# A change to a kernel

A Trainium2 kernel in Tile for eight cores. Each change is traced through the code before it is run; then its result is given, and at the end why.

## The inputs

From the reference program:

~~~python
D_MODEL = 1024
BATCH = 1
SEQ = 2048
DEPTH = 1
CTX_LEN = 256
GRID_W = 64
MIX_W = 2 * D_MODEL
SSD_W = MIX_W // 2
HY_W = MIX_W - SSD_W
SSD_HEADDIM = 64
SSD_HEADS = SSD_W // SSD_HEADDIM
SSD_GROUPS = 2
SSD_STATE = 128
SSD_CONV = 3
CHUNK = 128
HY_CONV = 3
HY_EMB = 33
HY_BANDS = (HY_EMB - 1) // 2
HY_FILT_W = 64
HY_TARGET = 1e-2
HY_FAST_PCT = 0.3
HY_SLOW_PCT = 1.5
HY_MIN_DECAY = math.log(HY_TARGET) / HY_SLOW_PCT
HY_MAX_DECAY = math.log(HY_TARGET) / HY_FAST_PCT
EPS = 1e-6
XBC_W = SSD_W + 2 * SSD_GROUPS * SSD_STATE
COL_ZS = 0
COL_XBC = COL_ZS + SSD_W
COL_DT = COL_XBC + XBC_W
COL_ZH = COL_DT + 2 * SSD_HEADS
COL_HY = COL_ZH + HY_W
IN_W = COL_HY + 3 * HY_W
kernel_name = 'hymba_ssd_hyena_prefix_dit'
~~~

The reference program's inputs, by name, type and shape, before any split over the cores:

~~~text
x: bfloat16 [1, 2048, 1024]
c: bfloat16 [1, 1024]
ctx: bfloat16 [1, 256, 1024]
c_ctx: bfloat16 [1024]
norm_w: bfloat16 [1, 1024]
ada_w: bfloat16 [1, 1024, 3072]
ada_b: bfloat16 [1, 3072]
w_in: bfloat16 [1, 1024, 6688]
ssd_conv_w: bfloat16 [1, 3, 1536]
ssd_conv_b: bfloat16 [1, 1536]
dt_bias: bfloat16 [1, 2, 16]
a_log: bfloat16 [1, 2, 16]
d_skip: bfloat16 [1, 2, 16]
hy_conv_w: bfloat16 [1, 3, 3072]
hy_conv_b: bfloat16 [1, 3072]
filt_w1: bfloat16 [1, 33, 64]
filt_b1: bfloat16 [1, 64]
filt_w2: bfloat16 [1, 64, 64]
filt_b2: bfloat16 [1, 64]
filt_w3: bfloat16 [1, 64, 64]
filt_b3: bfloat16 [1, 64]
filt_w4: bfloat16 [1, 64, 2048]
filt_freq: bfloat16 [1, 64]
hy_bias: bfloat16 [1, 1024]
gnorm_w: bfloat16 [1, 2048]
w_out: bfloat16 [1, 2048, 1024]
final_norm_w: bfloat16 [1024]
~~~

## The kernel

This version passes the check below. Parts that the changes do not touch are left out, as marked.

~~~python
import math
import numpy as np
import concourse.bass as bass
from concourse import mybir
import concourse.tile as tile
from concourse.libnrt import CoreAddress, logical_to_physical_core_id, get_dma_mask_from_physical
BF = mybir.dt.bfloat16
F32 = mybir.dt.float32
AF = mybir.ActivationFunctionType
OP = mybir.AluOpType
ALL = [list(range(8))]
EPS = 1e-6
W8 = ("core_a", "core_b", "hbm")
C_ZS, C_XBC, C_DT, C_ZH, C_HY = 0, 1024, 2560, 2592, 3616
def input_shard_spec():
    return {
        "x": (None, W8, None),
        "ctx": (None, W8, None),
        "ada_w": (None, None, W8),
        "ada_b": (None, W8),
        "dt_bias": (None, None, W8),
        "a_log": (None, None, W8),
        "d_skip": (None, None, W8),
        "hy_bias": (None, W8),
    }
def fft_consts():
# ... lines 27 to 29 left out
    kk = np.arange(32)
# ... lines 31 to 49 left out
    R = np.zeros((128, 64))
    I = np.zeros((128, 64))
# ... lines 52 to 70 left out
    G = np.zeros((2, 64, 2, 32))
    for m in range(2):
        G[m, :, m, :] = G1.reshape(64, 32)
    return (F1.reshape(128, 256), Mu.reshape(128, -1), Mi.reshape(128, -1),
            sp.reshape(128, -1), G.reshape(128, 64))
def perm_positions():
    j, m, n1 = np.meshgrid(np.arange(16), np.arange(4), np.arange(32), indexing="ij")
    return (64 * n1 + 4 * j + m).reshape(-1)
def kernel(tc, ins, outs):
    nc = tc.nc
    out = outs[0]
    V, A, P, T = nc.vector, nc.scalar, nc.gpsimd, nc.tensor
# ... lines 83 to 87 left out
    L = 2048
# ... lines 89 to 92 left out
    ph = (f * wv).astype(np.float64)
    feats = np.concatenate([t[:, None], np.cos(ph), -np.sin(ph)], axis=1).astype(np.float32)
    feats_p = np.ascontiguousarray(feats[pos].T)
    negt = np.ascontiguousarray(-t[pos].reshape(16, 128).T)
    deltas = np.abs(np.linspace(math.log(1e-2) / 1.5, math.log(1e-2) / 0.3, 1024, dtype=np.float32))
    k = np.arange(128)
    le = (k[:, None] <= k[None, :]).astype(np.float32)
    ge = (k[:, None] >= k[None, :]).astype(np.float32)
    gt = (k[:, None] > k[None, :]).astype(np.float32)
    lt = (k[:, None] < k[None, :]).astype(np.float32)
    masks = np.concatenate([le, ge, gt, lt, np.eye(128, dtype=np.float32)], axis=1)
    sgn = np.ones((128, 1), np.float32)
    sgn[:64] = -1.0
    d_F1 = nc.inline_tensor(F1.astype(bfn), name="cF1")
    Mu3 = Mu.reshape(128, 32, 128)
    Mu3 = np.concatenate([Mu3, Mu3[:, :, 0:64]], axis=2).reshape(128, -1)
    d_Mu = nc.inline_tensor(Mu3.astype(bfn), name="cMu")
    d_Mi = nc.inline_tensor(Mi.astype(bfn), name="cMi")
    d_sp = nc.inline_tensor(sp.astype(bfn), name="csp")
    d_G = nc.inline_tensor(G.astype(bfn), name="cG")
    d_feat = nc.inline_tensor(feats_p, name="cfeat")
    d_negt = nc.inline_tensor(np.concatenate([negt, sgn], axis=1), name="cnegt")
    d_delta = nc.inline_tensor(deltas.reshape(1, 1024), name="cdelta")
    d_mask = nc.inline_tensor(masks.astype(bfn), name="cmask")
    from contextlib import ExitStack
    with ExitStack() as es:
        cp = es.enter_context(tc.sbuf_pool(name="cp", bufs=1))
        xp = es.enter_context(tc.sbuf_pool(name="xp", bufs=1))
        wk = es.enter_context(tc.sbuf_pool(name="wk", bufs=2))
        pp = es.enter_context(tc.psum_pool(name="pp", bufs=1))
        share = dict(win="A", x0="A", yo1="A", sdf="BC", zz="BC", stt="BC", of0="hpv", of1="BC", yg1="xdt", x1="D", ys="D", o1_0="D",
                     yh="E", o1_1="E", cl="E", cvb="H", y2_1="A", xn="F", u="F", yg0="F", h3g="G", xcg="G", XTu="G", y2_0="G", xs="I", yo0="I",
                     w_bc="xdt", bc_in="hpv", w_dta="xsc", dl="BCc", cnn="junk", xdc="junk", cn="BC", ada_w="hpv", gb="src0", fnw="src1", craw="feat", gath0="H", gath1="cM")
        def sb(shape, dt, name):
            return cp.tile(shape, dt, name=name, tag=share.get(name, name))
        def wt(shape, dt, tag, bufs=2):
            return wk.tile(shape, dt, name=tag, tag=tag, bufs=bufs)
        def ps(tag, shape=(128, 512), dt=F32, bufs=None):
            if tag == "yT":
                return pp.tile(list(shape), dt, name="yT", tag="yT", bufs=2)
            return pp.tile(list(shape), dt, name=tag, tag="ps", bufs=6)
        SY, AC, PO = nc.sync, nc.scalar, nc.gpsimd
        class gated:
            def __init__(self, on):
                self.on = on
            def __enter__(self):
                state["gate"] = self.on
            def __exit__(self, *a):
                state["gate"] = None
        state = {"gate": None}
        sync_dma = SY.dma_start
        def ld(**kw):
            i = sync_dma(**kw)
            if state["gate"] is not None:
                a, b = (getattr(q, "ins", q) for q in (i, state["gate"]))
                tc.add_manual_dep(a, b.name, mybir.DependencyInfo(mybir.DependencyClass.Sync, mybir.DependencyReason.SCHED_ONLY), reason="gate")
            return i
# ... lines 150 to 160 left out
        ident = mk[:, 4, :]
        ngt = sb([128, 17], F32, "ngt")
        dl = sb([128, 128], F32, "dl")
        AC.dma_start(out=cvec[:, 0, :], in_=ins["c"][0].rearrange("(k p) -> p k", p=128))
        SY.dma_start(out=cvec[:, 1, :], in_=ins["c_ctx"][:].rearrange("(k p) -> p k", p=128))
        SY.dma_start(out=ada_w[:], in_=ins["ada_w"][0].rearrange("(k p) c -> p k c", p=128))
        PO.dma_start(out=cl[:], in_=ins["ctx"][0])
        AC.dma_start(out=adab[:], in_=ins["ada_b"][0].rearrange("(i p) -> p i", p=128))
        SY.dma_start(out=xl[:], in_=ins["x"][0].rearrange("(t p) d -> p t d", p=128))
# ... lines 170 to 174 left out
        SY.dma_start(out=mk[:].rearrange("p a b -> p (a b)"), in_=d_mask[:, :])
        SY.dma_start(out=feat[:], in_=d_feat[:, bass.ds(pid * 256, 256)])
        SY.dma_start(out=ngt[:], in_=d_negt[:, :])
        SY.dma_start(out=dl[:], in_=d_delta[0:1, bass.ds(pid * 128, 128)].broadcast_to([128, 128]))
        SY.dma_start(out=nw[:], in_=ins["norm_w"][0].rearrange("(k p) -> p k", p=128))
# ... lines 180 to 184 left out
        alg = sb([128, 2, 2], BF, "alg")
# ... lines 186 to 195 left out
        cM = sb([128, 10240], BF, "cM")
        cMu = cM[:, 0:6144].rearrange("p (a b) -> p a b", a=32)
        cMi = cM[:, 6144:10240].rearrange("p (a b) -> p a b", a=32)
        def ldw(name, col, eng):
            w = cp.tile([128, 8, 128], BF, name=name, tag="w", bufs=4)
            ld(out=w[:], in_=w_in[:, :, bass.ds(pid * 128 + col, 128)])
            return w
        w_dt = sb([128, 8, 2, 2], BF, "w_dt")
        w_dta = sb([128, 8, 32], BF, "w_dta")
        def f32(src, shape, name):
            o = sb(shape, F32, name)
            V.tensor_copy(o[:], src[:])
            return o
        neghalf = sb([128, 2], F32, "neghalf")
        V.memset(neghalf[:], -0.5)
        def rsqrt_mean(dst, ssum, n, np_=128):
            w = ssum.shape[-1]
            V.tensor_scalar(dst, ssum, 1.0 / n, EPS, OP.mult, OP.add)
            P.tensor_tensor(dst, dst, neghalf[0:np_, 0:w], OP.pow)
# ... lines 215 to 226 left out
        xg0 = xp.tile([128, 8, 8, 160], BF, name="xg0", offset=0)
        xg1 = xp.tile([128, 8, 8, 128], BF, name="xg1", offset=20480)
        sc1 = sb([64, 1], F32, "sc1")
        sc2 = sb([64, 3], F32, "sc2")
        MAGIC = 1.5 * 2.0 ** 23
# ... lines 232 to 234 left out
        ENG = mybir.EngineType
        with tc.manual_schedule(engines={ENG.DVE, ENG.Activation}):
            A.activation(svec[:].rearrange("p k i -> p i k"), cvec[:], AF.Silu)
            adps = ps("mm")
# ... lines 239 to 270 left out
            def layer(l):
                zp = ps("mm", (64, 256))
                T.matmul(zp[:], fw1f[:] if l == 0 else fw23f[:, l - 1, :], state["cur"][:], start=True, stop=True)
                yv = wt([64, 256], F32, "t1")
                rv = wt([64, 256], F32, "t2")
                V.tensor_scalar(yv[:], zp[:], sc1[:], sc2[:, l:l + 1], OP.mult, OP.add)
                V.tensor_scalar(rv[:], yv[:], MAGIC, MAGIC, OP.add, OP.subtract)
                V.tensor_tensor(yv[:], yv[:], rv[:], OP.subtract)
                hn = h3 if l == 2 else wt([64, 256], F32, "E")
                A.activation(hn[:], yv[:], AF.Sin, scale=6.283185)
                state["cur"] = hn
# ... lines 282 to 295 left out
            V.scalar_tensor_tensor(asc[:], adv[:, 8:16, :], 1.0, nw[:].unsqueeze(2).broadcast_to([128, 8, 2]), OP.add, OP.mult)
            def modulate(dst, src, kk, eng):
                if eng is V:
                    return V.tensor_scalar(dst, src, asc[:, kk, 0:1], adv[:, kk, 0:1], OP.mult, OP.add)
                return A.activation(dst, src, AF.Identity, scale=asc[:, kk, 0:1], bias=adv[:, kk, 0:1])
# ... lines 301 to 313 left out
        with tc.collective(replica_groups=ALL, shared_outs=[xg0[:], xg1[:], h3g[:]], sems=3) as cc:
            inc = cc.remote_dma_broadcast_einops(xg0[:].rearrange("p r k t -> p r (k t)"), src0[:].rearrange("p k t -> p (k t)"), remote_sem=cc.sems[0], repeat="R p f -> S p R f")
            inc1 = cc.remote_dma_broadcast_einops(xg1[:].rearrange("p r k t -> p r (k t)"), src1[:].rearrange("p k t -> p (k t)"), remote_sem=cc.sems[1], repeat="R p f -> S p R f")
            inc2 = cc.remote_dma_broadcast_einops(h3g[:], h3[:], remote_sem=cc.sems[2], repeat="R p f -> S p R f")
            cc.wait_inc(cc.sems[0], inc, acquire=[xg0[:]])
            cc.wait_inc(cc.sems[1], inc1, acquire=[xg1[:]])
            cc.wait_inc(cc.sems[2], inc2, acquire=[h3g[:]])
# ... lines 321 to 332 left out
        bc_in32 = sb([128, 8, 300], F32, "bc_in")
        bc_in = bc_in32[:].bitcast(BF)
        bc32 = sb([128, 8, 300], F32, "bc")
        bc = bc32[:].bitcast(BF)
        xcg = sb([128, 8, 256], BF, "xcg")
        ones = sb([128, 128], BF, "ones")
# ... lines 339 to 352 left out
        def flat(ap):
            return ap.rearrange("p a b -> p (a b)")
        hold = {}
        def g_bc():
            cvs = []
            cvb = sb([128, 4, 4, 64], F32, "cvb")
            def fin(i):
                A.activation(bc_in[:, 4 * (i % 2), 256 * (i // 2):256 * (i // 2) + 256], flat(cvs[i]), AF.Silu)
            for i in range(4):
                g, isc = i % 2, i // 2
                o = ps("mm", (128, 288))
                for kk in range(8):
                    T.matmul(o[:, 0:160], w_bc[:, kk, 128 * i:128 * i + 128], src0[:, kk, :], start=kk == 0, stop=kk == 7)
                for kk in range(8):
                    T.matmul(o[:, 160:288], w_bc[:, kk, 128 * i:128 * i + 128], src1[:, kk, :], start=kk == 0, stop=kk == 7)
                cv = cvb[:, i]
                cvs.append(cv)
                pv = o[:, 32:288].rearrange("p (r t) -> p r t", t=64)
                A.activation(cv, pv, AF.Identity, bias=bcwf[:, i, 3:4], scale=bcwf[:, i, 1:2])
                V.scalar_tensor_tensor(cv[:, :, 1:64], pv[:, :, 0:63], bcwf[:, i, 0:1], cv[:, :, 1:64], OP.mult, OP.add)
                V.scalar_tensor_tensor(cv[:, :, 0:63], pv[:, :, 1:64], bcwf[:, i, 2:3], cv[:, :, 0:63], OP.mult, OP.add)
                V.tensor_copy(bc_in[:, 4 * g, 512 + 32 * isc:544 + 32 * isc], o[:, 0:32])
                with tc.issue_after(last_src.ins):
                    V.tensor_copy(bc_in[:, 4 * g, 576 + 4 * isc:580 + 4 * isc], bcw[:, i, :])
                for j in range(4 * i, 4 * i + 4):
                    A.activation(win[:, j, :], dl[:], AF.Exp, scale=ngt[:, j:j + 1])
                yield
            od = ps("mm", (128, 2, 32))
            for t2 in range(2):
                for kk in range(8):
                    l = src1[:, kk, :] if t2 else src0[:, kk, 32:160]
                    T.matmul(od[:, t2, :], l, w_dta[:, kk, :], start=kk == 0, stop=kk == 7)
                V.tensor_copy(bc_in32[:, :, 292 + 4 * t2:296 + 4 * t2].rearrange("p s (d h) -> p s d h", d=2),
                              od[:, t2, :].rearrange("p (d s h) -> p s d h", d=2, h=2))
            for i in range(4):
                fin(i)
            xc_i = P.tensor_copy(xcg[:].rearrange("p k (r t) -> p k r t", r=8), xg0[:, :, :, 0:32].rearrange("p r k t -> p k r t"))
            for g in range(2):
                with tc.issue_after(xc_i.ins):
                    hold["last_bc"] = (V if g else P).tensor_copy(bc_in[:, 4 * g + 1:4 * g + 4, 0:584], bc_in[:, 4 * g, 0:584].unsqueeze(1).broadcast_to([128, 3, 584]))
            with tc.collective(replica_groups=ALL, shared_outs=[bc32[:]], sems=1, stream="b") as cc:
                inc = cc.remote_dma_broadcast_einops(bc32[:], bc_in32[:], remote_sem=cc.sems[0], rearrange="R p S f -> S p R f")
                cc.wait_inc(cc.sems[0], inc, acquire=[bc32[:]])
            yield
        def Bc(ch):
            return bc[:, ch // 2, 128 * (ch % 2):128 * (ch % 2) + 128]
        def Cc(ch):
            return bc[:, ch // 2, 256 + 128 * (ch % 2):384 + 128 * (ch % 2)]
        HH = sb([128, 2, 32, 128], BF, "H")
        Hr, Hi = HH[:, 0], HH[:, 1]
        def g_fwd(XT, res):
            As = wt([128, 32, 2, 64], BF, "big8", bufs=2)
            Asv = As[:].rearrange("p b r (j m) -> p j (b r) m", j=16)
            for j2 in range(8):
                o = ps("mm", (128, 2, 256))
                for jj in range(2):
                    T.matmul(o[:, jj, :], XT[:, 2 * j2 + jj, :], cF1[:], start=True, stop=True)
                src = o[:].rearrange("p j (q m) -> p j q m", m=4)
                if j2 % 2:
                    A.activation(Asv[:, 2 * j2:2 * j2 + 2], src, AF.Copy)
                else:
                    V.tensor_copy(Asv[:, 2 * j2:2 * j2 + 2], src)
                if j2 % 2:
                    yield
            A2 = wt([128, 32, 128], BF, "big8", bufs=2)
            for b8 in range(4):
                o = ps("tp", (128, 8, 128), BF)
                for b in range(8):
                    T.transpose(o[:, b, :], As[:, 8 * b8 + b].rearrange("p r n -> p (r n)"), ident)
                V.tensor_copy(A2[:, 8 * b8:8 * b8 + 8, :], o[:])
                yield
            res.append(A2)
        def g_filt():
            sdf = sb([128, 2, 16, 128], BF, "sdf")
            sf, df = sdf[:, 0], sdf[:, 1]
            for j2 in range(8):
                hp = ps("mm", (128, 2, 2, 128))
                for jj in range(2):
                    T.matmul(flat(hp[:, jj]), h3v[:, 2 * j2 + jj, :], flat(fw4sd[:]), start=True, stop=True)
                V.tensor_tensor(sdf[:, :, 2 * j2:2 * j2 + 2, :].rearrange("p u j c -> p j u c"), hp[:],
                                win[:, 2 * j2:2 * j2 + 2, :].unsqueeze(2).broadcast_to([128, 2, 2, 128]), OP.mult)
                if j2 == 0:
                    h0 = ps("mm", (1, 128))
                    T.matmul(h0[:], h3v[:, 0, 0:1], fw4[:, 0, :], start=True, stop=True)
                    V.tensor_tensor(sf[0:1, 0, :], h0[:], skp[:], OP.add)
                    V.tensor_copy(df[0:1, 0, :], h0[:])
                if j2 % 2:
                    yield
            for XT, H, which in ((sf, Hr, 0), (df, Hi, 1)):
                res = []
                yield from g_fwd(XT, res)
                A2 = res[0]
                for b4 in range(8):
                    o = ps("mm", (128, 4, 128))
                    for bb in range(4):
                        b = 4 * b4 + bb
                        if b == 0:
                            T.matmul(o[:, bb, :], csp[:, which, :], A2[:, b, :], start=True, stop=True)
                            continue
                        for hh in range(2):
                            T.matmul(o[64 * hh:64 * hh + 64, bb, :], cMu[:, b, 64 * which:64 * which + 64], A2[:, b, :], start=True, stop=True)
                    if which == 0:
                        V.tensor_copy(H[:, 4 * b4:4 * b4 + 4, :], o[:])
                    else:
                        A.activation(H[:, 4 * b4:4 * b4 + 4, :], o[:], AF.Copy, scale=ngt[:, 16:17])
                    if b4 % 2:
                        yield
        def proj(w, c, rh):
            o = ps("mm", (128, 512))
            for kk in range(8):
                if c == 0:
                    rhs = xg0[:, 4 * rh:4 * rh + 4, kk, 32:160]
                else:
                    rhs = xg1[:, 4 * rh:4 * rh + 4, kk, :]
                T.matmul(o[:], w[:, kk, :], rhs, start=kk == 0, stop=kk == 7)
            return o
        def tview(tl, c, rh):
            return tl[:, 1024 * c + 512 * rh:1024 * c + 512 * rh + 512]
        def g_conv(w, q, fin):
            pend = None
            def conv(c, rh, yb):
                o2 = ps("mm", (128, 8, 64))
                T.matmul(o2[:], dgc[:, q, 1, :], yb[:], start=True, stop=False, skip_group_check=True)
                T.matmul(o2[:, :, 1:64], dgc[:, q, 0, :], yb[:, :, 0:63], start=False, stop=False, skip_group_check=True)
                T.matmul(o2[:, :, 0:63], dgc[:, q, 2, :], yb[:, :, 1:64], start=False, stop=True, skip_group_check=True)
                fin(c, rh, flat(o2[:]))
            for c in range(2):
                for rh in range(2):
                    o = proj(w, c, rh)
                    yb = wt([128, 8, 64], BF, "yb", bufs=3)
                    A.activation(flat(yb[:]), o[:], AF.Copy)
                    if pend:
                        conv(*pend)
# ... lines 486 to 489 left out
        def g_gate(w, dst):
            for c in range(2):
                for rh in range(2):
                    o = proj(w, c, rh)
                    A.activation(tview(dst, c, rh), o[:], AF.Silu)
                    yield
        def tok(tl, ch):
            off = 1024 * (ch % 2) + 128 * (ch // 2)
            return tl[:, off:off + 128]
# ... lines 499 to 502 left out
        cpar = sb([128, 2, 4], F32, "cpar")
        dt = sb([128, 18, 4], F32, "dt")
        dn = sb([128, 18, 4], F32, "dn")
        aneg = sb([128, 4], F32, "aneg")
        abf = sb([128, 18, 4], BF, "abf")
        te = sb([128, 18, 4], F32, "te")
        ee = sb([128, 18, 4], F32, "ee")
        dec = sb([128, 18, 4], F32, "dec")
        eev = ee[:].rearrange("p c (d h) -> p c d h", d=2)
        gwf = sb([128, 2], F32, "gwf")
        dsum = sb([128, 1], F32, "dsum")
        def g_dt():
            with tc.issue_after(hold["last_bc"].ins):
                V.tensor_copy(gwf[:], gw[:])
                V.tensor_tensor(dsum[:], dsk[:, 0:1], dsk[:, 1:2], OP.add)
            yield from g_conv(w_xs, 0, lambda c, rh, o: A.activation(tview(xs, c, rh), o, AF.Silu, bias=scbf[:]))
            dtp = ps("mm", (128, 2, 4))
            for m in range(2):
                for kk in range(8):
                    T.matmul(dtp[:, m, :], xcg[:, kk, 128 * m:128 * m + 128], w_dt[:, kk].rearrange("p d h -> p (d h)"), start=kk == 0, stop=kk == 7)
            bias = dtb[:].rearrange("p d h -> p (d h)")
            V.tensor_tensor(dt[:, 16:18], dtp[:], bias.unsqueeze(1).broadcast_to([128, 2, 4]), OP.add)
            V.tensor_tensor(dt[:, 0:16].rearrange("p (r t) e -> p r t e", t=2), bc32[:, :, 292:300].rearrange("p r (t e) -> p r t e", t=2),
                            bias.unsqueeze(1).unsqueeze(1).broadcast_to([128, 8, 2, 4]), OP.add)
            V.tensor_scalar(dn[:], dt[:], -1.0, None, OP.mult)
            V.tensor_tensor(dn[:], dt[:], dn[:], OP.min)
            o = ps("mm", (128, 256))
            for kk in range(8):
                T.matmul(o[:], w_xs[:, kk, :], xcg[:, kk, :], start=kk == 0, stop=kk == 7)
            V.tensor_copy(craw[:].rearrange("p i (r t) -> p i r t", r=8), bc[:, :, 512:576].rearrange("p r (i t) -> p i r t", i=2))
            V.tensor_copy(cpar[:].rearrange("p i t -> p (i t)"), bc[:, 0, 576:584])
            cvs = []
            for src, w0, w1, w2, b in ((o[:], scwf[:, 0:1], scwf[:, 1:2], scwf[:, 2:3], scbf[:]),
                                       *((craw[:, i, :], cpar[:, i, 0:1], cpar[:, i, 1:2], cpar[:, i, 2:3], cpar[:, i, 3:4]) for i in range(2))):
                cv = wt([128, 256], F32, "cvx", bufs=3)
                A.activation(cv[:], src, AF.Identity, bias=b, scale=w1)
                V.scalar_tensor_tensor(cv[:, 1:256], src[:, 0:255], w0, cv[:, 1:256], OP.mult, OP.add)
                V.scalar_tensor_tensor(cv[:, 0:255], src[:, 1:256], w2, cv[:, 0:255], OP.mult, OP.add)
                cvs.append(cv)
            yield
            for cv, dst in zip(cvs, (xsc[:], BCc[:, 0, :], BCc[:, 1, :])):
                A.activation(dst, cv[:], AF.Silu)
            A.activation(dn[:], dn[:], AF.Exp)
            A.activation(dn[:], dn[:], AF.Ln, bias=1.0)
            A.activation(aneg[:], alg[:].rearrange("p d h -> p (d h)"), AF.Exp)
            V.scalar_tensor_tensor(dt[:], dt[:], 0.0, dn[:], OP.max, OP.add)
            V.scalar_tensor_tensor(abf[:], dt[:], -1.0, aneg[:].unsqueeze(1).broadcast_to([128, 18, 4]), OP.mult, OP.mult)
            yield
            yield
            cum = ps("mm", (128, 5, 72))
            ab2 = abf[:].rearrange("p c e -> p (c e)")
            for i, m in enumerate([mk[:, 2, :], mk[:, 3, :], mk[:, 0, :], mk[:, 1, :], ones[:]]):
                T.matmul(cum[:, i, :], m, ab2, start=True, stop=True)
            cmv = cum[:].rearrange("p i (c d h) -> p i c d h", d=2, h=2)
            tev = te[:].rearrange("p c (d h) -> p c d h", d=2)
            for d in range(2):
                A.activation(tev[:, :, d, :], cmv[:, d, :, d, :], AF.Exp)
                A.activation(eev[:, :, d, :], cmv[:, 2 + d, :, d, :], AF.Exp)
            A.activation(dec[:].rearrange("p c e -> p (c e)"), cum[:, 4, :], AF.Exp)
            yield
        def g_states():
            xdt = hold["xdt"] = sb([128, 16, 2, 128], BF, "xdt")
            stt = hold["stt"] = sb([128, 18, 256], BF, "stt")
            xdc = sb([128, 2, 2, 128], BF, "xdc")
            pend = None
            def fin(c0, n, bt, xe):
                for q2 in range(0, n, 2):
                    so = ps("ss", (128, 2, 256))
                    for q in range(2):
                        T.matmul(so[:, q, :], bt[:, q2 + q, :], xe[:, q2 + q, :], start=True, stop=True)
                    A.activation(stt[:, c0 + q2:c0 + q2 + 2, :], so[:], AF.Copy)
            for grp in ([16, 17], [0, 1, 2, 3], [12, 13, 14, 15], [4, 5, 6, 7], [8, 9, 10, 11]):
                n, c0 = len(grp), grp[0]
                xt = ps("tp", (128, 4, 2, 128), BF)
                for q, ch in enumerate(grp):
                    if ch < 16:
                        xc, bcc = tok(xs, ch), Bc(ch)
                    else:
                        xc, bcc = xsc[:, 128 * (ch - 16):128 * (ch - 15)], BCc[:, 0, 128 * (ch - 16):128 * (ch - 15)]
                    T.transpose(xt[:, q, 0, :], xc, ident)
                    T.transpose(xt[:, q, 1, :], bcc, ident)
                bt = wt([128, 4, 128], BF, "bt", bufs=2)
                V.tensor_copy(bt[:, 0:n], xt[:, 0:n, 1, :])
                xd = xdc[:] if c0 == 16 else xdt[:, c0:c0 + n]
                for d in range(2):
                    V.tensor_tensor(xd[:, :, d, :].rearrange("p c (h q) -> p c h q", h=2),
                                    xt[:, 0:n, 0, :].rearrange("p c (h q) -> p c h q", h=2),
                                    dt[:, c0:c0 + n, 2 * d:2 * d + 2].unsqueeze(3).broadcast_to([128, n, 2, 64]), OP.mult)
                xe = wt([128, 4, 256], BF, "am", bufs=2)
                P.tensor_tensor(xe[:, 0:n].rearrange("p c (e q) -> p (c e) q", e=4), xd.rearrange("p c d (h q) -> p (c d h) q", h=2),
                                te[:, c0:c0 + n].rearrange("p c e -> p (c e)").unsqueeze(2).broadcast_to([128, 4 * n, 64]), OP.mult)
                yield
                if pend:
                    fin(*pend)
                pend = (c0, n, bt, xe)
            yield
            fin(*pend)
            hpv = hold["hpv"] = sb([128, 16, 2, 128], BF, "hpv")
            orders = [[16, 17] + list(range(16)), [17, 16] + list(range(15, -1, -1))]
            prevs = [stt[:, orders[d][0], 128 * d:128 * d + 128] for d in range(2)]
            for n in range(1, 18):
                for d in range(2):
                    ch, prev = orders[d][n], prevs[d]
                    if ch < 16:
                        P.tensor_copy(hpv[:, ch, d, :], prev)
                    if n == 17:
                        continue
                    nxt = wt([128, 128], F32, f"st{d}", bufs=3)
                    for h in range(2):
                        hs, dc = slice(64 * h, 64 * h + 64), dec[:, ch, 2 * d + h:2 * d + h + 1]
                        V.scalar_tensor_tensor(nxt[:, hs], prev[:, hs], dc, stt[:, ch, 128 * d + 64 * h:128 * d + 64 * h + 64], OP.mult, OP.add)
                    prevs[d] = nxt[:]
            yield
        x1 = sb([128, 2048], BF, "x1")
        u = sb([128, 2048], BF, "u")
        uw = u[:].rearrange("p (q r c a) -> p c a r q", r=8, c=2, a=2)
        def fin_v(c, rh, o):
            o2 = o.rearrange("p (r a q) -> p a r q", r=4, a=2)
            for a in range(2):
                V.scalar_tensor_tensor(uw[:, c, a, 4 * rh:4 * rh + 4], o2[:, a], hcbf[:, 2:3],
                                       tview(x1, c, rh).rearrange("p (r a q) -> p a r q", r=4, a=2)[:, a], OP.add, OP.mult)
        def g_x1v():
            yield from g_conv(w_x1, 2, lambda c, rh, o: A.activation(tview(x1, c, rh), o, AF.Identity, bias=hcbf[:, 1:2]))
            yield from g_conv(w_v, 3, fin_v)
        def g_spec():
            XTu = sb([128, 16, 128], BF, "XTu")
            uv = u[:].rearrange("p (j q) -> p j q", j=16)
            for j8 in range(2):
                o = ps("tp", (128, 8, 128), BF)
                for j in range(8):
                    T.transpose(o[:, j, :], uv[:, 8 * j8 + j], ident)
                V.tensor_copy(XTu[:, 8 * j8:8 * j8 + 8, :], o[:])
                yield
            res = []
            yield from g_fwd(XTu, res)
            A2 = res[0]
            Y = hold["Y"] = wt([128, 32, 128], BF, "big8", bufs=2)
            for b4 in range(8):
                o1 = ps("mm", (128, 4, 128))
                o2 = ps("mm", (128, 4, 128))
                for bb in range(4):
                    b = 4 * b4 + bb
                    T.matmul(o1[:, bb, :], cMu[:, b, 0:128], A2[:, b, :], start=True, stop=True)
                for bb in range(4):
                    b = 4 * b4 + bb
                    T.matmul(o2[:, bb, :], cMu[:, b, 64:192], A2[:, b, :], start=True, stop=True)
                t1 = wt([128, 4, 128], BF, "t1")
                t2 = wt([128, 4, 128], BF, "t2")
                V.tensor_tensor(t1[:], o1[:], Hr[:, 4 * b4:4 * b4 + 4, :], OP.mult)
                V.tensor_tensor(t2[:], o2[:], Hi[:, 4 * b4:4 * b4 + 4, :], OP.mult)
                P.tensor_tensor(Y[:, 4 * b4:4 * b4 + 4, :], t1[:], t2[:], OP.add)
                yield
        yg32 = [None, None]
        yo32 = [None, None]
        rrs = [None, None]
        def exchange(i):
            yo32[i] = sb([128, 8, 130], F32, f"yo{i}")
            with tc.collective(replica_groups=ALL, shared_outs=[yo32[i][:]], sems=1, stream=f"y{i}") as cc:
                inc = cc.remote_dma_broadcast_einops(yo32[i][:], yg32[i][:], remote_sem=cc.sems[0], rearrange="R p S f -> S p R f")
                cc.wait_inc(cc.sems[0], inc, acquire=[yo32[i][:]])
            sst = wt([128, 2], F32, "sst")
            V.tensor_reduce(sst[:], yo32[i][:, :, 128:130].rearrange("p r e -> p e r"), axis=mybir.AxisListType.X, op=OP.add)
            rrs[i] = wt([128, 2], F32, "rr")
            rsqrt_mean(rrs[i][:], sst[:], 1024)
        def g_ssd(zs):
# ... lines 668 to 674 left out
            def close(c4):
                sl = slice(512 * c4, 512 * c4 + 512)
                V.scalar_tensor_tensor(ys[:, sl], xs[:, sl], dsum[:], yTs[c4][:], OP.mult, OP.add)
                V.tensor_tensor(ys[:, sl], ys[:, sl], zs[:, sl], OP.mult)
                c, r4 = c4 // 2, 4 * (c4 % 2)
                V.tensor_scalar(yg[:, r4:r4 + 4, 128 * c:128 * c + 128], ys[:, sl].rearrange("p (r t) -> p r t", r=4), gwf[:, 0:1], None, OP.mult)
                A.activation(y2[:, sl], ys[:, sl], AF.Square)
            def sums(c4):
                c, r4 = c4 // 2, 4 * (c4 % 2)
                so = ps("mm", (128, 4))
                for q in range(4):
                    T.matmul(so[:, q:q + 1], y2[:, 512 * c4 + 128 * q:512 * c4 + 128 * q + 128], ones[:, 0:1], start=True, stop=True)
                V.tensor_copy(yg32[0][:, r4:r4 + 4, 128 + c], so[:])
            def fin(c4, cq, ch, M, ti):
                if cq == 0:
                    yTs[c4] = ps("yT", (128, 512))
                yc = yTs[c4][:, 128 * cq:128 * cq + 128]
                for h in range(2):
                    for d in range(2):
                        T.matmul(yc[64 * h:64 * h + 64, :], xdt[:, ch, d, 64 * h:64 * h + 64], M[:, d, h, :], start=d == 0, stop=False, skip_group_check=True)
                for d in range(2):
                    T.matmul(yc, ti[:, d].rearrange("p h q -> p (h q)"), ident, start=False, stop=d == 1, skip_group_check=True)
                if cq == 3:
                    close(c4)
            for c4 in range(4):
                for cq in range(4):
# ... lines 701 to 713 left out
                    E = wt([128, 2, 2, 128], BF, "E")
# ... lines 715 to 720 left out
                    M = wt([128, 2, 2, 128], BF, "M", bufs=3)
# ... lines 722 to 736 left out
        def g_x0(zh):
            x0 = hold["x0"] = sb([128, 2048], BF, "x0")
            yield from g_conv(w_x0, 1, lambda c, rh, o: V.scalar_tensor_tensor(tview(x0, c, rh), o, hcbf[:, 0:1], tview(zh, c, rh), OP.add, OP.mult))
        def g_inv():
            Y, x0 = hold["Y"], hold["x0"]
            Bs = wt([128, 64, 2, 32], BF, "big8", bufs=2)
            for b4 in range(8):
                o = ps("mm", (128, 4, 2, 64))
                for bb in range(4):
                    T.matmul(o[:, bb].rearrange("p r n -> p (r n)"), Y[:, 4 * b4 + bb, :], cMi[:, 4 * b4 + bb, :], start=True, stop=True)
                dst = Bs[:, :, :, 4 * b4:4 * b4 + 4].rearrange("p n r b -> p r n b")
                src = o[:].rearrange("p b r n -> p r n b")
                for rr_ in range(2):
                    if b4 % 2:
                        A.activation(dst[:, rr_], src[:, rr_], AF.Copy)
                    else:
                        V.tensor_copy(dst[:, rr_], src[:, rr_])
                yield
            Bt = wt([128, 32, 128], BF, "big8", bufs=2)
            for b8 in range(4):
                o = ps("tp", (128, 8, 128), BF)
                for b in range(8):
                    m = 8 * b8 + b
                    T.transpose(o[:, b, :], Bs[:, 2 * m:2 * m + 2].rearrange("p n r b -> p (n r b)"), ident)
                V.tensor_copy(Bt[:, 8 * b8:8 * b8 + 8, :], o[:])
                yield
            yh = sb([128, 2048], BF, "yh")
            for m8 in range(4):
                o = ps("mm", (128, 16, 32))
                for m in range(8):
                    T.matmul(flat(o[:, 2 * m:2 * m + 2, :]), Bt[:, 8 * m8 + m, :], cG[:], start=True, stop=True)
                for c in range(2):
                    dv = yh[:, 1024 * c:1024 * c + 1024].rearrange("p (r a n) -> p r a n", r=8, a=2)[:, :, :, 16 * m8:16 * m8 + 16]
                    xv = x0[:, 1024 * c:1024 * c + 1024].rearrange("p (r a n) -> p r a n", r=8, a=2)[:, :, :, 16 * m8:16 * m8 + 16]
                    ov = o[:].rearrange("p n (r c a) -> p c r a n", r=8, c=2)[:, c]
                    V.tensor_tensor(dv, ov, xv, OP.mult)
                yield
            y2 = sb([128, 2048], BF, "y2_1")
            yg32[1] = sb([128, 8, 130], F32, "yg1")
            yg = yg32[1][:].bitcast(BF)
            A.activation(y2[:, 0:1024], yh[:, 0:1024], AF.Square)
            V.tensor_tensor(y2[:, 1024:2048], yh[:, 1024:2048], yh[:, 1024:2048], OP.mult)
            V.tensor_scalar(yg[:, :, 0:256].rearrange("p r (c t) -> p c r t", c=2), yh[:].rearrange("p (c r t) -> p c r t", r=8, c=2), gwf[:, 1:2], None, OP.mult)
            yield
            so = ps("mm", (128, 2, 8))
            for b in range(16):
                T.matmul(so[:, b // 8, b % 8:b % 8 + 1], y2[:, 128 * b:128 * b + 128], ones[:, 0:1], start=True, stop=True)
            V.tensor_copy(yg32[1][:, :, 128:130].rearrange("p s t -> p t s"), so[:])
            exchange(1)
            yield
        gb = []
        def g_gb():
            gb.append(sb([128, 1024], BF, "gb"))
            for hf in range(2):
                o = ps("mm")
                for kk in range(4):
                    dg = wt([128, 128], BF, "dg")
                    with tc.issue_after(hold["last_bc"].ins):
                        V.tensor_scalar(dg[:], ident, adv[:, 16 + 4 * hf + kk, 0:1], None, OP.mult)
                    T.matmul(o[:, 128 * kk:128 * kk + 128], ones[:], dg[:], start=True, stop=True)
                A.activation(gb[0][:, 512 * hf:512 * hf + 512], o[:], AF.Copy)
                yield
        def g_oproj(i, tt, wo, o1):
            for hf in range(2):
                o = ps("mm")
                yv = yo32[i][:].bitcast(BF)
                for R in range(8):
                    T.matmul(o[:], yv[:, R, 128 * tt:128 * tt + 128], wo[:, 8 * i + R, 512 * hf:512 * hf + 512], start=R == 0, stop=R == 7)
                sl = slice(512 * hf, 512 * hf + 512)
                tg = wt([128, 512], F32, "am")
                V.scalar_tensor_tensor(tg[:], o[:], rrs[i][:, tt:tt + 1], gb[0][:, sl], OP.mult, OP.mult)
                V.tensor_tensor(o1[:, sl], tg[:], xl[:, tt, sl] if i == 0 else o1[:, sl], OP.add)
                yield
        def drive(*gens):
            live = list(gens)
            while live:
                for it in list(live):
                    g, n = it
                    for _ in range(n):
                        try:
                            next(g)
                        except StopIteration:
                            live.remove(it)
                            break
        def take(g, n):
            for _ in range(n):
                if next(g, "end") == "end":
                    return
        with tc.manual_schedule(engines={ENG.PE, ENG.Activation}):
            drive((g_bc(), 1))
            with gated(hold["last_bc"]):
                ld(out=cM[:, 0:6144], in_=d_Mu[:, :])
                w_x1 = ldw("w_x1", C_HY + 1024, SY)
                w_v = ldw("w_v", C_HY + 2048, SY)
                w_x0 = ldw("w_x0", C_HY, SY)
                cG = sb([128, 64], BF, "cG")
                ld(out=cG[:], in_=d_G[:, :])
                ld(out=cM[:, 6144:10240], in_=d_Mi[:, :])
            filt = g_filt()
            gdt = g_dt()
            take(gdt, 2)
            take(filt, 1)
            while True:
                if next(gdt, "end") == "end":
                    break
                take(filt, 2)
            gst, gx = g_states(), g_x1v()
            while True:
                if next(gst, "end") == "end":
                    break
                take(filt, 3)
                if next(filt, "end") == "end":
                    take(gx, 1)
            drive((filt, 1))
            drive((gx, 1))
            w_zs = ldw("w_zs", C_ZS, SY)
            w_zh = ldw("w_zh", C_ZH, SY)
            spec = g_spec()
            zz = sb([128, 2, 2048], BF, "zz")
            zs, zh = zz[:, 0], zz[:, 1]
            def g_z():
                yield from g_gate(w_zs, zs)
                yield from g_gate(w_zh, zh)
            drive((spec, 2), (g_z(), 1))
            wo = xp.tile([128, 16, 1024], BF, name="wo", offset=0)
            def g_x0inv():
                yield from g_x0(zh)
                wor = ins["w_out"][0].rearrange("(k p) c -> p k c", p=128)
                for i in range(4):
                    SY.dma_start(out=wo[:, 4 * i:4 * i + 4, :], in_=wor[:, 4 * i:4 * i + 4, :])
                yield from g_inv()
            tail = g_x0inv()
            ssd = g_ssd(zs)
            while True:
                if next(ssd, "end") == "end":
                    break
                if next(ssd, "end") == "end":
                    break
                take(tail, 1)
            drive((g_gb(), 1))
            fnw = sb([128, 1024], BF, "fnw")
            SY.dma_start(out=fnw[:], in_=ins["final_norm_w"][:].unsqueeze(0).broadcast_to([128, 1024]))
            o1t = [sb([128, 1024], F32, f"o1_{tt}") for tt in range(2)]
            def g_os():
                for tt in range(2):
                    yield from g_oproj(0, tt, wo, o1t[tt])
            drive((tail, 3), (g_os(), 1))
            gath = []
            for tt in range(2):
                g32 = sb([128, 4096], F32, f"gath{tt}")
                gath.append(g32[:].bitcast(BF).rearrange("p (r d) -> p r d", r=8))
            ofs = []
            for tt in range(2):
                o1 = o1t[tt]
                fs = wt([128, 2], F32, "fs")
                fj = sb([128, 1024], BF, "junk")
                hf = 0
                for _ in g_oproj(1, tt, wo, o1):
                    sl = slice(512 * hf, 512 * hf + 512)
                    A.activation(fj[:, sl], o1[:, sl], AF.Square, accum_out=fs[:, hf:hf + 1])
                    V.tensor_tensor(o1[:, sl], o1[:, sl], fnw[:, sl], OP.mult)
                    hf += 1
                fr = wt([128, 1], F32, "frr")
                V.tensor_tensor(fr[:], fs[:, 0:1], fs[:, 1:2], OP.add)
                rsqrt_mean(fr[:], fr[:], 1024)
                of = sb([128, 1024], BF, f"of{tt}")
                V.tensor_scalar(of[:, 0:512], o1[:, 0:512], fr[:], None, OP.mult)
                A.activation(of[:, 512:1024], o1[:, 512:1024], AF.Copy, scale=fr[:])
                ofs.append(of)
        orv = out[0].rearrange("(r t p) d -> t p r d", r=8, t=2)
        for tt in range(2):
            with tc.collective(replica_groups=ALL, shared_outs=[gath[tt]], sems=2, stream=f"o{tt}") as cc:
                for arm in tc.SwitchCoreId([mybir.EngineType.Pool], n=128):
# ... lines 910 to 912 left out
                    R = arm.logical % 8
# ... lines 914 to 918 left out
                    else:
# ... lines 920 to 924 left out
                        for hf in range(2):
                            cc.wait_inc(cc.sems[hf], tot, acquire=[gath[tt][:, 4 * hf:4 * hf + 4]])
            with tc.If(pid == 0):
                SY.dma_start(out=orv[tt, :, 0], in_=ofs[tt][:])
# ... lines 929 to 932 left out
~~~

## The check

Each version is built for the chip and then run in the instruction-level simulator with its race detector on. The run must end, and the outputs must be finite and agree with the reference within bounds. A version can fail by a data race, a semaphore race, a deadlock, NaN or inf, wrong values, a read of memory that it has not written, or a refusal by the build. The simulator fills memory that was never written with NaN and refuses most reads of bytes that still belong to an earlier tile. Tile gives a tile its slot at its first write; tiles of one tag take their slots in the order in which the code first writes them, while other ready work may be reordered; a deadlock over slots is found when the kernel is built.

## Change 1, to the kernel above

~~~diff
--- before.py
+++ after.py
@@ -105,7 +105,7 @@
     sgn[:64] = -1.0
     d_F1 = nc.inline_tensor(F1.astype(bfn), name="cF1")
     Mu3 = Mu.reshape(128, 32, 128)
-    Mu3 = np.concatenate([Mu3, Mu3[:, :, 0:64]], axis=2).reshape(128, -1)
+    Mu3 = np.concatenate([Mu3, -Mu3[:, :, 0:64]], axis=2).reshape(128, -1)
     d_Mu = nc.inline_tensor(Mu3.astype(bfn), name="cMu")
     d_Mi = nc.inline_tensor(Mi.astype(bfn), name="cMi")
     d_sp = nc.inline_tensor(sp.astype(bfn), name="csp")
@@ -386,10 +386,11 @@
                               od[:, t2, :].rearrange("p (d s h) -> p s d h", d=2, h=2))
             for i in range(4):
                 fin(i)
-            xc_i = P.tensor_copy(xcg[:].rearrange("p k (r t) -> p k r t", r=8), xg0[:, :, :, 0:32].rearrange("p r k t -> p k r t"))
+            seen = sb([1, 2], BF, "seen")
+            xc_i = P.tensor_copy(seen[:], xg0[0:1, 0, 0, 0:2])
             for g in range(2):
-                with tc.issue_after(xc_i.ins):
-                    hold["last_bc"] = (V if g else P).tensor_copy(bc_in[:, 4 * g + 1:4 * g + 4, 0:584], bc_in[:, 4 * g, 0:584].unsqueeze(1).broadcast_to([128, 3, 584]))
+                with tc.issue_after((xc_i if g else last_src).ins):
+                    hold["last_bc"] = V.tensor_copy(bc_in[:, 4 * g + 1:4 * g + 4, 0:584], bc_in[:, 4 * g, 0:584].unsqueeze(1).broadcast_to([128, 3, 584]))
             with tc.collective(replica_groups=ALL, shared_outs=[bc32[:]], sems=1, stream="b") as cc:
                 inc = cc.remote_dma_broadcast_einops(bc32[:], bc_in32[:], remote_sem=cc.sems[0], rearrange="R p S f -> S p R f")
                 cc.wait_inc(cc.sems[0], inc, acquire=[bc32[:]])
@@ -449,12 +450,17 @@
                         if b == 0:
                             T.matmul(o[:, bb, :], csp[:, which, :], A2[:, b, :], start=True, stop=True)
                             continue
-                        for hh in range(2):
-                            T.matmul(o[64 * hh:64 * hh + 64, bb, :], cMu[:, b, 64 * which:64 * which + 64], A2[:, b, :], start=True, stop=True)
-                    if which == 0:
-                        V.tensor_copy(H[:, 4 * b4:4 * b4 + 4, :], o[:])
+                        T.matmul(o[0:64, bb, :], cMu[:, b, 64 * which:64 * which + 64], A2[:, b, :], start=True, stop=True)
+                    if b4 == 0:
+                        A.activation(H[:, 0, :], o[:, 0, :], AF.Copy, scale=1.0 - 2 * which)
+                    lo = 0 if b4 else 1
+                    if b4 % 2 == 0:
+                        V.tensor_scalar(H[0:64, 4 * b4 + lo:4 * b4 + 4, :], o[0:64, lo:4], 1.0 - 2 * which, None, OP.mult)
                     else:
-                        A.activation(H[:, 4 * b4:4 * b4 + 4, :], o[:], AF.Copy, scale=ngt[:, 16:17])
+                        A.activation(H[0:64, 4 * b4:4 * b4 + 4, :], o[0:64], AF.Copy, scale=1.0 - 2 * which)
+                    if b4 % 4 == 3:
+                        lo = 1 if b4 == 3 else 16
+                        SY.dma_start(out=H[64:128, lo:4 * b4 + 4, :], in_=H[0:64, lo:4 * b4 + 4, :])
                     if b4 % 2:
                         yield
         def proj(w, c, rh):
@@ -512,6 +518,7 @@
         gwf = sb([128, 2], F32, "gwf")
         dsum = sb([128, 1], F32, "dsum")
         def g_dt():
+            P.tensor_copy(xcg[:].rearrange("p k (r t) -> p k r t", r=8), xg0[:, :, :, 0:32].rearrange("p r k t -> p k r t"))
             with tc.issue_after(hold["last_bc"].ins):
                 V.tensor_copy(gwf[:], gw[:])
                 V.tensor_tensor(dsum[:], dsk[:, 0:1], dsk[:, 1:2], OP.add)
@@ -613,6 +620,18 @@
                         V.scalar_tensor_tensor(nxt[:, hs], prev[:, hs], dc, stt[:, ch, 128 * d + 64 * h:128 * d + 64 * h + 64], OP.mult, OP.add)
                     prevs[d] = nxt[:]
             yield
+        gb = []
+        def g_gb():
+            gb.append(sb([128, 1024], BF, "gb"))
+            for hf in range(2):
+                o = ps("mm")
+                for kk in range(4):
+                    dg = wt([128, 128], BF, "dg")
+                    with tc.issue_after(hold["last_bc"].ins):
+                        V.tensor_scalar(dg[:], ident, adv[:, 16 + 4 * hf + kk, 0:1], None, OP.mult)
+                    T.matmul(o[:, 128 * kk:128 * kk + 128], ones[:], dg[:], start=True, stop=True)
+                A.activation(gb[0][:, 512 * hf:512 * hf + 512], o[:], AF.Copy)
+                yield
         x1 = sb([128, 2048], BF, "x1")
         u = sb([128, 2048], BF, "u")
         uw = u[:].rearrange("p (q r c a) -> p c a r q", r=8, c=2, a=2)
@@ -761,6 +780,9 @@
                 V.tensor_copy(Bt[:, 8 * b8:8 * b8 + 8, :], o[:])
                 yield
             yh = sb([128, 2048], BF, "yh")
+            y2 = sb([128, 2048], BF, "y2_1")
+            yg32[1] = sb([128, 8, 130], F32, "yg1")
+            yg = yg32[1][:].bitcast(BF)
             for m8 in range(4):
                 o = ps("mm", (128, 16, 32))
                 for m in range(8):
@@ -770,13 +792,12 @@
                     xv = x0[:, 1024 * c:1024 * c + 1024].rearrange("p (r a n) -> p r a n", r=8, a=2)[:, :, :, 16 * m8:16 * m8 + 16]
                     ov = o[:].rearrange("p n (r c a) -> p c r a n", r=8, c=2)[:, c]
                     V.tensor_tensor(dv, ov, xv, OP.mult)
-                yield
-            y2 = sb([128, 2048], BF, "y2_1")
-            yg32[1] = sb([128, 8, 130], F32, "yg1")
-            yg = yg32[1][:].bitcast(BF)
-            A.activation(y2[:, 0:1024], yh[:, 0:1024], AF.Square)
-            V.tensor_tensor(y2[:, 1024:2048], yh[:, 1024:2048], yh[:, 1024:2048], OP.mult)
-            V.tensor_scalar(yg[:, :, 0:256].rearrange("p r (c t) -> p c r t", c=2), yh[:].rearrange("p (c r t) -> p c r t", r=8, c=2), gwf[:, 1:2], None, OP.mult)
+                if m8 < 3:
+                    yield
+            for c in range(2):
+                sl = slice(1024 * c, 1024 * c + 1024)
+                V.tensor_scalar(yg[:, :, 128 * c:128 * c + 128], yh[:, sl].rearrange("p (r t) -> p r t", r=8), gwf[:, 1:2], None, OP.mult)
+                A.activation(y2[:, sl], yh[:, sl], AF.Square)
             yield
             so = ps("mm", (128, 2, 8))
             for b in range(16):
@@ -784,18 +805,6 @@
             V.tensor_copy(yg32[1][:, :, 128:130].rearrange("p s t -> p t s"), so[:])
             exchange(1)
             yield
-        gb = []
-        def g_gb():
-            gb.append(sb([128, 1024], BF, "gb"))
-            for hf in range(2):
-                o = ps("mm")
-                for kk in range(4):
-                    dg = wt([128, 128], BF, "dg")
-                    with tc.issue_after(hold["last_bc"].ins):
-                        V.tensor_scalar(dg[:], ident, adv[:, 16 + 4 * hf + kk, 0:1], None, OP.mult)
-                    T.matmul(o[:, 128 * kk:128 * kk + 128], ones[:], dg[:], start=True, stop=True)
-                A.activation(gb[0][:, 512 * hf:512 * hf + 512], o[:], AF.Copy)
-                yield
         def g_oproj(i, tt, wo, o1):
             for hf in range(2):
                 o = ps("mm")
@@ -825,30 +834,30 @@
         with tc.manual_schedule(engines={ENG.PE, ENG.Activation}):
             drive((g_bc(), 1))
             with gated(hold["last_bc"]):
-                ld(out=cM[:, 0:6144], in_=d_Mu[:, :])
                 w_x1 = ldw("w_x1", C_HY + 1024, SY)
                 w_v = ldw("w_v", C_HY + 2048, SY)
+                ld(out=cM[:, 0:6144], in_=d_Mu[:, :])
                 w_x0 = ldw("w_x0", C_HY, SY)
                 cG = sb([128, 64], BF, "cG")
                 ld(out=cG[:], in_=d_G[:, :])
                 ld(out=cM[:, 6144:10240], in_=d_Mi[:, :])
-            filt = g_filt()
-            gdt = g_dt()
+            filt, gdt, gx = g_filt(), g_dt(), g_x1v()
             take(gdt, 2)
-            take(filt, 1)
+            for _ in range(3):
+                take(filt, 1)
+                take(gdt, 1)
             while True:
+                take(filt, 1)
+                take(gx, 1)
                 if next(gdt, "end") == "end":
                     break
-                take(filt, 2)
-            gst, gx = g_states(), g_x1v()
+            gst = g_states()
             while True:
                 if next(gst, "end") == "end":
                     break
-                take(filt, 3)
-                if next(filt, "end") == "end":
-                    take(gx, 1)
-            drive((filt, 1))
-            drive((gx, 1))
+                take(filt, 2)
+                take(gx, 1)
+            drive((filt, 2), (gx, 1), (g_gb(), 1))
             w_zs = ldw("w_zs", C_ZS, SY)
             w_zh = ldw("w_zh", C_ZH, SY)
             spec = g_spec()
@@ -867,13 +876,13 @@
                 yield from g_inv()
             tail = g_x0inv()
             ssd = g_ssd(zs)
+            n = 0
             while True:
                 if next(ssd, "end") == "end":
                     break
-                if next(ssd, "end") == "end":
-                    break
-                take(tail, 1)
-            drive((g_gb(), 1))
+                n += 1
+                if n % 2 == 0 or n > 12:
+                    take(tail, 1)
             fnw = sb([128, 1024], BF, "fnw")
             SY.dma_start(out=fnw[:], in_=ins["final_norm_w"][:].unsqueeze(0).broadcast_to([128, 1024]))
             o1t = [sb([128, 1024], F32, f"o1_{tt}") for tt in range(2)]
~~~

### Trace

1. The hunks in order.
- `Mu3`: third 64-column block of `cMu` negated.
- `g_bc`: new `seen` [1,2], read of `xg0`; the `xcg` copy leaves; both broadcast copies into `bc_in` go to DVE.
- `g_filt`: matmuls for b > 0 fill only `o[0:64]`; H evacuated in halves, `H[64:128]` except column 0 filled by SBUF-to-SBUF DMA on SY.
- `g_dt`: the `xcg` copy (tag "G") arrives.
- `g_gb`/`gb` (tag "src0"): moved up, driven earlier.
- `g_inv`: `y2`, `yg32[1]` created earlier; squares and scaling split per `c`; one yield fewer.
- Driver: the `cM` load moves behind `w_v`; new interleaving of `filt`, `gdt`, `gx`, `gst`; `tail` taken more often after 12 `ssd` steps.

2. Sign of the spectrum product. Before, `o2` was [Mi, Mr] and Hi carried `ngt[:, 16:17]`, -1 on partitions 0-63 and +1 on 64-127. Now `o2` is [Mi, -Mr], and Hi carries `1.0 - 2 * which` = -1 everywhere. Low half: Mi times -Hi, unchanged. High half: (-Mr)(-Hi) = Mr·Hi, unchanged. For b = 0 the csp result is also negated on all partitions, and `cMu[:, 0, 64:192]` has its last block negated with it. The filter's own slices, `64 * which:64 * which + 64`, end at column 128 and miss the altered block. The values agree.

3. Coverage of H. At b4 = 0, ACT writes `H[:, 0, :]` on 128 partitions from the csp matmul, and DVE writes `H[0:64, 1:4]`. At b4 = 3, lo = 1 and the DMA copies columns 1:16; at b4 = 7, lo = 16 and it copies 16:32. Column 0 already has both halves. Rows 64-127 of the b > 0 PSUM columns are not written, but they are not read either: `o[0:64, lo:4]` and `o[0:64]`. No unwritten byte is read. DVE and ACT both read the bank at b4 = 0, in one tile, and Tile orders the pair.

4. `seen` and the copies. POOL reads SBUF `xg0` and writes SBUF, which is legal. `bc_in[:, 4 * g, 0:584]` is complete: 0:512 by `fin`, 512:576 and 576:584 by DVE. For g = 1, `issue_after(xc_i.ins)` names a POOL instruction while the copy is on DVE, so it adds no edge; the copy's data dependencies stay tracked. Nothing reads `seen`. No fault.

5. `xcg`, tag "G", after `h3g`. Could its write wait for filter matmuls that PE issues later? The last four lines of `g_conv` are left out, so its yield count is not fixed by the print, and whether `h3v` views `h3g` is left out too. With five yields, `dtp` falls in gdt step 6, after filt take 4, the take that ends the `h3v` reads. This is left open and not used for the verdict.

6. `gb` early: tag "src0" held `src0`, last read by `g_bc`'s matmuls. `ones`, `adv` and `ident` exist, and `hold["last_bc"]` is set. `g_inv`'s earlier tile() calls take no slot until first write. `yg` and `y2` still cover 0:2048 by two halves. No fault.

7. Tag "BC": `share` gives `sdf="BC"`, `zz="BC"`, `stt="BC"`, and `cp` has `bufs=1`. So `stt`'s first write needs `sdf` released, and `sdf` holds both `sf` and `df`. When does `filt` read `df` last? Count its yields:
- takes 1-4: the j2 loop, one yield per two trips;
- takes 5-8: `g_fwd(sf)` matmuls; 9-12: its transposes;
- takes 13-16: the Hr b4 loop;
- takes 17-20: `g_fwd(df)` matmuls, which read `df`.
So `sdf` is released only after take 20.

8. When is `stt` first written? In `g_states`, step 1 does group [16, 17]; step 2 sets `pend` and does [0..3]; step 3 runs `fin`, whose `A.activation(stt[:, c0 + q2:c0 + q2 + 2, :], so[:], AF.Copy)` is the first write. It is on ACT, and `tc.manual_schedule(engines={ENG.PE, ENG.Activation})` keeps PE and ACT in written order.

9. The old driver, taking five `g_conv` yields: `gdt` yields 5 + 4 = 9. Takes of `filt`: 1, then 2 for each of steps 3-9, giving 15; after gst step 1, 18; after step 2, 21. Step 3 comes with 21 ≥ 20, so all `df` reads precede the `stt` write.

10. The new driver by hand. `take(gdt, 2)`; three trips of filt 1, gdt 1 give filt 3, gdt 5. While loop: filt 4, gx 1, gdt 6; filt 5, gx 2, gdt 7; filt 6, gx 3, gdt 8; filt 7, gx 4, gdt 9; filt 8, gx 5, gdt end, break. Then gst step 1, filt 10, gx 6; step 2, filt 12, gx 7; step 3 runs `fin` with filt at 12. The `df` reads of takes 17-20 stand after the `stt` write in the code. Would another `g_conv` yield count close this? Each extra yield adds one take; reaching 20 needs eight more in the four hidden lines. One fewer makes it worse.

11. Does being later only delay, or block? ACT stops at the `stt` copy, waiting for the release of `sdf`. Every later ACT instruction is behind it. PE goes on in order, with six "ps" slots for everything except `yT`. Slots that only ACT can free from here:
- the `so` of group [16, 17]: 1;
- filt takes 13-14: b4 = 0 (ACT reads `o[:, 0, :]`), b4 = 1, b4 = 3: 3 more, 4 in all;
- gx 8: with five yields per conv this is a `proj` tile of `w_v`, read by `A.activation(flat(yb[:]), o[:], AF.Copy)`: 5;
- gst step 4, `fin` of [0..3]: two `so` tiles: 7.
The seventh finds no slot. Even without counting gx, `so` 1 + 3 + 2 fills all six, and the next PSUM tile waits.

12. So PE cannot reach takes 17-20. Even with unlimited PSUM, the `df` transposes' inputs and the odd H evacuations come from ACT. The cycle: ACT's `stt` copy waits for `sdf`'s release; that waits for the PE matmuls on `df`; PE waits for PSUM slots that ACT must free behind the `stt` copy. DVE and POOL work cannot break it, since these tiles have ACT readers. The order on both engines is fixed, so no reordering by the scheduler escapes.

13. The remaining places, briefly. `yb` has `bufs=3`, and each conv holds one pending and one new tile, so the gdt/gx overlap fits. `u` (tag "F") follows `xn`, which is finished before the exchange. Tag "w" keeps its writing order `w_x1`, `w_v`, `w_x0`, `w_zs`, `w_zh`. The later `tail` pacing depends on `g_ssd`, partly left out, and lies beyond the stall.

14. Weighing: values, coverage and operand legality hold. The slower filter pacing, 12 takes before the `stt` write where the `df` reads end only with take 20, is certain on every schedule and is met at the build, when slots are assigned. The forecast is a deadlock over the "BC" slot.

Verdict before the run: it deadlocks (chance of passing: 5 in 100).

### Result

The version deadlocked.

~~~text
concourse.bass_interp.DeadlockException: Deadlock detected!
Tile wo_1661 (needed by I-1999, InstDMACopy from kernel.py::875) is waiting for a slot of tag 'offset=0 bytes=32768 bufs=1 align_bytes=32' of pool 'xp' (bufs=1); live tiles on the bytes of that tag's free slots: xg0_175, xg1_176.
Tile dg_1288 (needed by I-1289, InstTensorScalarPtr from kernel.py::631) is waiting for a slot of tag 'dg' (without tag= or offset=, a tile's tag is its name) of pool 'wk' (bufs=2); all of that tag's slots are held by dg_1282, dg_1285.
Tile yo0_2179 (needed by I-2181, InstRemoteDMABroadcastHostgenTriggerAnt from kernel.py::679) is waiting for a slot of tag 'I' of pool 'cp' (bufs=1); all of that tag's slots are held by xs_378.
Tile gath1_2364 (needed by I-2721, InstRemoteDMABroadcastHostgenTriggerAnt from kernel.py::917) is waiting for a slot of tag 'cM' of pool 'cp' (bufs=1); all of that tag's slots are held by cM_158.
Tile stt_808 (needed by I-908, InstActivation from kernel.py::580) is waiting for a slot of tag 'BC' of pool 'cp' (bufs=1); all of that tag's slots are held by sdf_573.
Tile ss_971 (needed by I-972, InstMatmult from kernel.py::579) is waiting for a slot of tag 'ps' of pool 'pp' (bufs=6); all of that tag's slots are held by mm_924, mm_931, mm_943, mm_950, ss_905, ss_967.
If the tiles on a line above must be live at the same time, raise bufs= for their tag or give some of them another tag.
If tiles on the same bytes must be live at the same time, give one of them other bytes, for example with offset= or a larger ring window.
Core 0, ins I-929, InstActivation from kernel.py::455 deadlocked waiting for instruction I-908, InstActivation from kernel.py::580 to start in instruction I-929
Core 0, ins I-930, InstTensorScalarPtr from kernel.py::458 deadlocked waiting for instruction I-929, InstActivation from kernel.py::455 to complete in instruction I-930
[cut]
~~~

## Trying a fix

Steps 7 to 11 found it: stt_808, first written by I-908, waits for tag BC held by sdf_573, with filt at take 12 of 20; ss_971 then finds six held slots. A repair must supply more takes before the third gst step, by pacing, since BC has one slot; eight put all the df matmuls before it.

~~~diff
--- before.py
+++ after.py
@@ -852,4 +852,5 @@
                 if next(gdt, "end") == "end":
                     break
+            take(filt, 10)
             gst = g_states()
             while True:
~~~

With five yields per conv, filt stands at 18 before g_states, at 20 after its first step and at 22 after its second, so the df matmuls precede the first stt write with two takes to spare. No tile is added; big8 and H keep their writing order. The risk is a second fault behind the stall: the early gb, the H copy by DMA, or the tail pacing beside the left-out g_ssd lines. None was found in the printed code. Chance of passing: 84 in 100.

The patched version passed the check.

The pass confirms that the slot deadlock is gone and that the early `gb`, the H copy by DMA and the `tail` pacing pass with it; it was not run on a chip. The patch cures the fault, but ten takes no longer interleave with `gdt`, `gst` or `gx`. "by pacing" is too strict: a separate slot for `stt`, where SBUF has room for it, is another way. By pacing, eight takes suffice. `take(filt, 3)` in the `gdt` loop also gives 18, untested. All these counts rest on five yields of `g_conv`, whose last lines are left out.

## Why change 1 failed

The rule is Tile's slot rule together with the manual order of PE and ACT: a single-slot tag's next tile waits for all uses of the tile before it, and no ACT instruction written behind a stalled ACT instruction can overtake it. The older driver protected these lines: with five yields per conv (partly left out), each of its `gst` rounds made `take(filt, 3)` and one step in `next(filt, "end")`, so 15 became 19 and then 23.

On a chip. The build stops while the instructions are being ordered, so no program exists and nothing reaches a chip.

The trace in hindsight. Steps 7 to 12 decided it, above all step 10's 12 takes against the 20 of step 7.

Step 9 miscounts the old driver: it overlooks that `next(filt, "end")` also advances `filt`, so the counts after `gst` steps 1 and 2 are 19 and 23, not 18 and 21; its conclusion stands. Step 12's remark on unlimited PSUM does not support its claim: the `df` transposes come only at takes 21-24 and PE reads no H, so neither holds back the `df` matmuls of takes 17-20. In this run the PSUM slots do. With unlimited slots PE would still stop before take 17, for a reason that the step does not give: with five yields per conv, gx step 9 comes before it, and its `conv` matmuls read the `yb` of gx step 8, which ACT writes only behind the `stt` copy.

The message bears out step 11's count: its five tiles before the new pair are `ss_905`, `mm_924`, `mm_931`, `mm_943` and, likely, `mm_950` as the gx `proj` tile; `ss_967` took the sixth slot and `ss_971` was the seventh. Steps 9 to 11 rested on five yields of the partly left-out `g_conv`. The pass settles step 5's doubt for the patched pacing. The `tail` pacing left open in step 13 also stands in the patched version.

To carry over. When a driver that interleaves generators is re-paced, count for each single-slot tag how many takes precede the new tile's first write and how many the old tile's last read needs: where that write is on an engine kept in written order and the old tile's last read waits, through data or PSUM slots, for work written behind it on that engine, the difference cannot be made up.
